# A change to a kernel

A Trainium2 kernel in raw Bass. Each change is traced through the code before it is run; then its result is given, and at the end why.

## The inputs

From the reference program:

~~~python
D_MODEL = 1024
BATCH = 1
SEQ = 1024
DEPTH = 1
DEC_BATCH = 8
DEC_SEQ = 8
PAST_LEN = 256
PAGE_SIZE = 128
H_DIFF = 4
HD_DIFF = 64
W_DIFF = H_DIFF * 2 * HD_DIFF
H_SB = 8
HD_SB = 64
W_SB = H_SB * HD_SB
N_BUCKETS = 32
MAX_DISTANCE = 128
Q_BLOCK = 128
PEER_HEADS = 8
PEER_KEYS = 128
PEER_TOPK = 16
PEER_KD = 128
N_EXPERTS = PEER_KEYS * PEER_KEYS
PEER_BLOCK = 256
EPS = 1e-6
IN_WIDTHS = (W_DIFF, W_DIFF, W_DIFF, W_SB, W_SB, W_SB, D_MODEL, D_MODEL)
W_IN = sum(IN_WIDTHS)
SPLIT_POINTS = tuple(sum(IN_WIDTHS[:i + 1]) for i in range(len(IN_WIDTHS) - 1))
kernel_name = "hybrid_diffattn_stickbreak_peer_step"
_drawn_inputs = setup_inputs
def setup_inputs(seed: int = 0) -> dict:
    key = jax.random.key(seed)
    ks = jax.random.split(key, 24)
    f32 = jnp.float32
    def nrm(k, shape, scale):
        return jax.random.normal(k, shape, f32) * scale
    n_pages = PAST_LEN // PAGE_SIZE
    n_used = DEC_BATCH * n_pages
    n_pool = n_used + (n_used + 3) // 4
    page_table = jax.random.permutation(ks[0], n_pool)[:n_used].reshape(DEC_BATCH, n_pages).astype(jnp.int32)
    return {
        "x_prompt": nrm(ks[1], (BATCH, SEQ, D_MODEL), 1.0),
        "x_sample": nrm(ks[2], (DEC_BATCH, DEC_SEQ, D_MODEL), 1.0),
        "cache_k_diff": nrm(ks[3], (DEPTH, n_pool, PAGE_SIZE, H_DIFF, 2 * HD_DIFF), 1.0),
        "cache_v_diff": nrm(ks[4], (DEPTH, n_pool, PAGE_SIZE, H_DIFF, 2 * HD_DIFF), 1.0),
        "cache_k_sb": nrm(ks[5], (DEPTH, n_pool, PAGE_SIZE, H_SB, HD_SB), 1.0),
        "cache_v_sb": nrm(ks[6], (DEPTH, n_pool, PAGE_SIZE, H_SB, HD_SB), 1.0),
        "page_table": page_table,
        "rel_bias": nrm(ks[7], (N_BUCKETS, H_DIFF), 0.5),
        "norm_mix": 1.0 + nrm(ks[8], (DEPTH, D_MODEL), 0.01),
        "w_in": nrm(ks[9], (DEPTH, D_MODEL, W_IN), D_MODEL ** -0.5),
        "lambda_q1": nrm(ks[10], (DEPTH, HD_DIFF), 0.1),
        "lambda_k1": nrm(ks[11], (DEPTH, HD_DIFF), 0.1),
        "lambda_q2": nrm(ks[12], (DEPTH, HD_DIFF), 0.1),
        "lambda_k2": nrm(ks[13], (DEPTH, HD_DIFF), 0.1),
        "subln_gain": 1.0 + nrm(ks[14], (DEPTH, 2 * HD_DIFF), 0.01),
        "w_proj_diff": nrm(ks[15], (DEPTH, W_DIFF, D_MODEL), W_DIFF ** -0.5),
        "w_proj_sb": nrm(ks[16], (DEPTH, W_SB, D_MODEL), W_SB ** -0.5),
        "w_out": nrm(ks[17], (DEPTH, D_MODEL, D_MODEL), D_MODEL ** -0.5),
        "norm_ffn": 1.0 + nrm(ks[18], (DEPTH, D_MODEL), 0.01),
        "peer_w_query": nrm(ks[19], (DEPTH, D_MODEL, PEER_HEADS * PEER_KD), D_MODEL ** -0.5),
        "peer_sub_keys": nrm(ks[20], (DEPTH, PEER_HEADS, 2, PEER_KEYS, PEER_KD // 2), (PEER_KD // 2) ** -0.5),
        "peer_u": nrm(ks[21], (DEPTH, N_EXPERTS, D_MODEL), D_MODEL ** -0.5),
        "peer_v": nrm(ks[22], (DEPTH, N_EXPERTS, D_MODEL), PEER_HEADS ** -0.5),
        "norm_final": 1.0 + nrm(ks[23], (D_MODEL,), 0.01),
    }
def setup_inputs(seed=0):
    import zlib
    import numpy as np
    out = dict(_drawn_inputs(seed))
    spreads = {}
    factors = {'norm_mix': 3.284,
     'lambda_q1': 6.052,
     'subln_gain': 21.727,
     'norm_ffn': 16.04,
     'norm_final': 33.849}
    for name, (base, spread) in spreads.items():
        noise = np.random.default_rng([zlib.crc32(name.encode()), seed]).standard_normal(out[name].shape)
        drawn = base * np.exp(spread * noise) if base else spread * noise
        out[name] = __import__('jax').numpy.asarray(drawn.astype(out[name].dtype))
    for name, factor in factors.items():
        out[name] = (out[name] * factor).astype(out[name].dtype)
    return out
~~~

## The kernel

This version passes the check below. Parts that the changes do not touch are left out, as marked.

~~~python
from contextlib import ExitStack
import numpy as np
import concourse.bass as bass
from concourse import mybir
F32 = mybir.dt.float32
U32 = mybir.dt.uint32
I32 = mybir.dt.int32
ALU = mybir.AluOpType
ACT = mybir.ActivationFunctionType
AX = mybir.AxisListType.X
ds = bass.ds
P = 128
D = 1024
KD = D // P
NPT = 8
NS = 64
SEQ = NPT * P
T = SEQ + NS
W_IN = 5120
CH = 512
NCH = W_IN // CH
HA = 4
HB = 8
NB_DEC = 8
TD = 8
SLAB = 512
SLAB_AT = SEQ - SLAB
LINE = SLAB + P
PAGES = 2
PAST = PAGES * P
KS = PAST + TD
PH = 8
TK = 16
NSLOT = PH * TK
LONG = 4
NPAIR = LONG * TK + (TK - LONG) * LONG
R = 9
NDG = 6
DIAG_AHEAD = 4
BEATS = 128
ULAG = 6
VLAG = 24
GROUP = 16
JOIN_0 = 2
# ... lines 45 to 51 stand in the diff
EPS = 1e-6
QA, KA, VA, QB, KB, VB, GA, GB = 0, 512, 1024, 1536, 2048, 2560, 3072, 4096
NEG = -1e30
LOWEST = -3.0e38
LAM_INIT = 0.2
RELW = 2 * SEQ
def distance_onehot():
    rel = (SEQ - 1) - np.arange(RELW)
    n = np.maximum(rel, 0)
    exact = BUCKETS // 2
    ratio = np.log(np.maximum(n, 1).astype(np.float32) / np.float32(exact)) / np.float32(np.log(MAXD / exact))
    large = np.minimum(exact + (ratio * (BUCKETS - exact)).astype(np.int32), BUCKETS - 1)
    bucket = np.where(n < exact, n, large)
    hot = np.zeros((BUCKETS + 2, RELW), np.float32)
    hot[bucket, np.arange(RELW)] = 1.0
    hot[BUCKETS, rel < 0] = 1.0
    hot[BUCKETS + 1, rel == 0] = 1.0
    return hot
def mask_rows():
    rows = np.zeros((BUCKETS + 2, HA + 1), np.float32)
    rows[BUCKETS, :] = NEG
    rows[BUCKETS + 1, HA] = NEG
    return rows
def build(nc, a, o):
    ctx = ExitStack()
    nc.disable_value_cache = True
    def dram(name, shape):
        return nc.dram_tensor(name, shape, F32, kind="Internal").ap()
    def semaphore(name):
        return ctx.enter_context(nc.semaphore(name))
    proj_d = dram("proj_d", (T, W_IN))
    attn_d = dram("attn_d", (NS, D))
    dist_d = dram("dist_d", (HA + 1, LINE))
    slab_d = dram("slab_d", (HA + 1, P, SLAB))
    x_all = [a["x_prompt"].rearrange("b s d -> (b s) d"), a["x_sample"].rearrange("b s d -> (b s) d")]
    w_in = a["w_in"][0].rearrange("(k p) n -> p k n", p=P)
    y_out = [o[0].rearrange("b s d -> (b s) d"), o[1].rearrange("b s d -> (b s) d")]
    kv_out = [[o[n].rearrange("l b s h e -> (l b s) (h e)") for n in group] for group in ((2, 3, 4, 5), (6, 7, 8, 9))]
    with ctx:
        ps = ctx.enter_context(nc.psum_tensor("ps", [P, 8, CH], F32))
        def both(b):
            return ps[:, b:b + 2, :].rearrange("p b c -> p (b c)")
        def keep(name, shape, dt=F32):
            return ctx.enter_context(nc.sbuf_tensor(name, shape, dt))
        ident = keep("ident", [P, P])
        gain_mix = keep("gain_mix", [P, D])
        gain_sub = keep("gain_sub", [P, P])
        neg_lam = keep("neg_lam", [P, 1])
        eps_t = keep("eps_t", [P, 1])
        subkT = keep("subkT", [P, PH, 2 * P])
        half_scale = keep("half_scale", [P, 2])
        keyT = keep("keyT", [P, KD, SEQ])
        val = keep("val", [P, NPT, D])
        gain_ffn = keep("gain_ffn", [P, D])
        gain_fin = keep("gain_fin", [P, D])
        xT_end = keep("xT_end", [P, KD, P + NS])
        s_out = semaphore("kv_out")
        s_gffn = semaphore("t_gain_ffn")
# ... lines 110 to 117 stand in the diff
            return slice(t * P, t * P + P) if t < NPT else slice(SEQ, T)
        def height(t):
            return P if t < NPT else NS
        def xT_of(t, k0, k1):
            if t < NPT - 1:
                first = (t + 1) * P
                return keyT[:, k0:k1, first:first + P]
            first = (t - NPT + 1) * P
            return xT_end[:, k0:k1, first:first + height(t)]
        def b_weights(j):
            return val[:, 3 + j, :].rearrange("p (k c) -> p k c", c=CH)
        def b_out(n):
            return val[:, NPT - 1, n * CH:(n + 1) * CH]
        def b_source(c, j):
            return w_in[:, 2 * j:2 * j + 2, c * CH:(c + 1) * CH]
        def projected(c, t):
            if c in KV_OF:
                rows = tile_rows(t) if t < NPT else slice(0, NS)
                return kv_out[t // NPT][KV_OF[c]][rows, :]
            return proj_d[tile_rows(t), c * CH:(c + 1) * CH]
        with ExitStack() as stage:
            def sb(name, shape, dt=F32):
                return stage.enter_context(nc.sbuf_tensor(name, shape, dt))
            WB = KD // 4
            NWR = 4
            xhi = sb("xhi", [P, KD, FIRST * P])
            xlo = sb("xlo", [P, KD, FIRST * P])
            whi = sb("whi", [P, 2, KD, CH])
            wlo = sb("wlo", [P, 2, KD, CH])
            wraw = sb("wraw", [P, NWR, WB, CH])
            pout = sb("pout", [P, 3, CH])
            xin = sb("xin", [P, 2, D])
            xn = [sb("xn", [P, D])[:], val[:, NPT - 1, :]]
            sq = val[:, 2, :]
            slab = val[:, 3:6, :].rearrange("p a (b c) -> p (a b) c", c=SLAB)
            hot = val[0:BUCKETS + 2, 6, 0:LINE]
# ... lines 154 to 160 stand in the diff
            diff = sb("diff", [P, 1])
            flip = sb("flip", [P, P])
            ssum = sb("ssum", [P, NPT + 1])
            rms = sb("rms", [P, NPT + 1])
            rstd = sb("rstd", [P, NPT + 1])
            s_x = [semaphore(f"p_x{n}") for n in range(2)]
            s_w = [semaphore(f"p_w{n}") for n in range(NWR)]
            s_sum = semaphore("p_sum")
            s_rms = semaphore("p_rms")
            s_rstd = semaphore("p_rstd")
            s_xn = semaphore("p_xn")
            s_xT = semaphore("p_xT")
            s_xhi = semaphore("p_xhi")
            s_xlo = semaphore("p_xlo")
            s_xc = semaphore("p_xc")
            s_whi = semaphore("p_whi")
            s_wlo = semaphore("p_wlo")
            s_mm = semaphore("p_mm")
            s_ev = semaphore("p_ev")
            s_st = [semaphore(f"p_st{n}") for n in range(3)]
            s_climb = semaphore("k_climb")
            s_gain = semaphore("c_gain")
            s_gsub = semaphore("c_gsub")
            s_lam = semaphore("c_lam")
            s_subk = semaphore("c_subk")
            s_tab = semaphore("c_tab")
            s_ident = semaphore("c_ident")
            s_eps = semaphore("c_eps")
            s_zero = semaphore("c_zero")
            s_dot = semaphore("c_dot")
            s_exp = semaphore("c_exp")
            s_link = semaphore("c_link")
            s_dist = semaphore("c_dist")
            s_dcopy = semaphore("c_dcopy")
            s_skT = semaphore("c_skT")
            s_skc = semaphore("c_skc")
            s_store = semaphore("c_store")
            s_flip = semaphore("k_flip")
            s_flipped = semaphore("k_flipped")
            s_slab = semaphore("k_slab")
            s_slab_out = semaphore("k_slab_out")
            s_kT = semaphore("k_kT")
            s_kTc = semaphore("k_kTc")
            NT = NPT + 1
            NSL = HA + 1
            NU = NCH * FIRST
            direct = [n for n in range(NU) if n // FIRST in (2, 5)]
            asked = [n for n in range(NU) if n // FIRST in (0, 3) and n % FIRST == 0]
            passing = [n for n in range(NU) if n not in direct and n not in asked]
            FLIP_AT = 3
            keyed = [n for n in range(NU) if n // FIRST in (1, 4)]
            def as_f32r(ap):
                return ap.bitcast(mybir.dt.float32r)
            def unit_out(n):
                c, t = n // FIRST, n % FIRST
                if n in passing:
                    return pout[:, passing.index(n) % 3, :]
                if n in asked:
                    return gain_fin[:, (c // 3) * CH:(c // 3 + 1) * CH]
                return val[:, t, (c // 3) * CH:(c // 3 + 1) * CH]
            with nc.Block() as block:
                def load_x(sp, t):
                    if t >= 2:
                        sp.wait_ge(s_xn, t - 1)
                    src = x_all[0][t * P:(t + 1) * P, :] if t < NPT else x_all[1]
                    sp.dma_start(xin[0:height(t), t % 2, :], src).then_inc(s_x[t % 2], 16)
                def load_w(sp, n):
                    c, q = n // 4, n % 4
                    if n >= NWR:
                        sp.wait_ge(s_wlo, n - NWR + 1)
                    sp.dma_start(wraw[:, n % NWR], w_in[:, q * WB:(q + 1) * WB, c * CH:(c + 1) * CH]).then_inc(s_w[n % NWR], 16)
                @block.sync
                def _(sp):
                    load_x(sp, 0)
# ... lines 235 to 242 stand in the diff
                    sp.wait_ge(s_store, 16)
                    sp.wait_ge(s_dot, 2)
                    sp.dma_start(gain_ffn[:], a["norm_ffn"][0:1, :].broadcast_to([P, D])).then_inc(s_gffn, 16)
                def load_climb(pool, j):
                    pool.dma_start(slab[:, j, :], bass.AP(tensor=dist_d.tensor, offset=j * LINE,
                                                          ap=[[1, P], [1, SLAB]])).then_inc(s_climb, 16)
                def store_slab(pool, j):
                    pool.wait_ge(s_slab, j + 1)
                    pool.dma_start(slab_d[j, :, :], slab[:, j, :]).then_inc(s_slab_out, 16)
                @block.gpsimd
                def _(pool):
                    pool.memset(ident[:], 0.0).then_inc(s_zero, 1)
                    pool.wait_ge(s_zero, 1)
                    pool.affine_select(out=ident[:], in_=ident[:], compare_op=ALU.not_equal, fill=1.0,
                                       base=0, pattern=[[-1, P]], channel_multiplier=1).then_inc(s_ident, 1)
                    pool.memset(eps_t[:], EPS).then_inc(s_eps, 1)
                    pool.memset(flip[:], 0.0).then_inc(s_flip, 1)
                    pool.wait_ge(s_flip, 1)
                    pool.affine_select(out=flip[:], in_=flip[:], compare_op=ALU.not_equal, fill=1.0,
                                       base=1 - P, pattern=[[1, P]], channel_multiplier=1).then_inc(s_flip, 1)
                    pool.memset(subkT[:], 0.0).then_inc(s_zero, 1)
                    pool.wait_ge(s_dcopy, 2)
                    pool.dma_start(dist_d[:, :], dist).then_inc(s_store, 16)
                    pool.wait_ge(s_store, 16)
                    for j in range(NSL):
                        load_climb(pool, j)
                    for n in range(NU):
                        c, t = n // FIRST, n % FIRST
                        if n not in asked:
                            pool.wait_ge(s_ev, n + 1)
                            m = pool.dma_start(projected(c, t), unit_out(n))
                            if n in passing:
                                m.then_inc(s_st[passing.index(n) % 3], 16)
                            else:
                                m.then_inc(s_out, 16)
                        if t == FIRST - 1 and 0 <= c - FLIP_AT - 1 < NSL:
                            store_slab(pool, c - FLIP_AT - 1)
                    for n in range(3):
                        pool.wait_ge(s_st[n], 16 * len(passing[n::3]))
                    pool.wait_ge(s_out, 16 * len(direct))
                    pool.wait_ge(s_slab_out, 16 * NSL)
                @block.vector
                def _(dve):
                    def norm(t):
                        rows = height(t)
                        dve.wait_ge(s_rms, t + 1)
                        nc.vector.reciprocal(rstd[0:rows, t:t + 1], rms[0:rows, t:t + 1]).then_inc(s_rstd, 1)
                        dve.wait_ge(s_rstd, t + 1)
                        if t >= 2:
                            dve.wait_ge(s_xT, 2 * (t - 1))
                        else:
                            dve.wait_ge(s_gain, 16)
                        nc.vector.scalar_tensor_tensor(out=xn[t % 2][0:rows, :], in0=xin[0:rows, t % 2, :],
                                                       scalar=rstd[0:rows, t:t + 1], in1=gain_mix[0:rows, :],
                                                       op0=ALU.mult, op1=ALU.mult).then_inc(s_xn, 1)
                    def split_x(t):
                        for g in range(2):
                            dst = slice(4 * g, 4 * g + 4), slice(t * P, t * P + P)
                            dve.wait_ge(s_xhi, 2 * t + g + 1)
                            src = ps[:, g, :].rearrange("p (k r) -> p k r", r=P)
                            nc.vector.tensor_tensor(as_f32r(xlo[:, dst[0], dst[1]]), src, xhi[:, dst[0], dst[1]],
                                                    ALU.subtract).then_inc(s_xlo, 1)
                    def split_w(n):
                        c, q = n // 4, n % 4
                        blocks = slice(q * WB, (q + 1) * WB)
                        if c >= 2:
                            dve.wait_ge(s_mm, FIRST * (c - 1))
                        dve.wait_ge(s_whi, n + 1)
                        nc.vector.tensor_tensor(as_f32r(wlo[:, c % 2, blocks, :]), wraw[:, n % NWR], whi[:, c % 2, blocks, :],
                                                ALU.subtract).then_inc(s_wlo, 1)
                    def take_slab(j):
                        dve.wait_ge(s_flipped, j + 1)
                        nc.vector.tensor_copy(slab[:, j, :], ps[:, 6 + j % 2, :]).then_inc(s_slab, 1)
                    def take_dist():
                        for n in range(2):
                            cols = slice(n * CH, min((n + 1) * CH, LINE))
                            dve.wait_ge(s_dist, n + 1)
                            nc.vector.tensor_copy(dist[:, cols], ps[0:HA + 1, 6 + n, 0:cols.stop - cols.start]).then_inc(s_dcopy, 1)
                    def take_sub_keys():
                        dve.wait_ge(s_skT, PH)
                        dve.wait_ge(s_zero, 2)
                        for half in range(2):
                            rows = slice(64 * half, 64 * half + 64)
                            nc.vector.tensor_copy(subkT[rows, :, half * P:(half + 1) * P],
                                                  both(6)[rows, :].rearrange("p (h n) -> p h n", n=P)).then_inc(s_skc, 1)
                    def lam_dots():
                        dve.wait_ge(s_lam, 64)
                        for n in range(2):
                            nc.vector.tensor_tensor_reduce(out=prod[:, n, :], in0=lams[:, 2 * n, :], in1=lams[:, 2 * n + 1, :],
                                                           scale=1.0, scalar=0.0, op0=ALU.mult, op1=ALU.add,
                                                           accum_out=dots[:, n:n + 1]).then_inc(s_dot, 1)
                    def lam():
                        dve.wait_ge(s_exp, 1)
                        nc.vector.tensor_tensor(diff[:], expd[:, 1:2], expd[:, 0:1], ALU.subtract).then_inc(s_link, 1)
                        dve.wait_ge(s_link, 1)
                        nc.vector.tensor_scalar_add(neg_lam[:], diff[:], -LAM_INIT).then_inc(s_link, 1)
                        dve.wait_ge(s_gsub, 16)
                        nc.vector.tensor_scalar_mul(gain_sub[:], gain_sub[:], 1.0 - LAM_INIT).then_inc(s_link, 1)
                        for m in range(2):
                            nc.vector.memset(half_scale[64 * m:64 * m + 64, m:m + 1], 0.125)
                            nc.vector.memset(half_scale[64 * m:64 * m + 64, 1 - m:2 - m], 0.0)
                    norm(0)
                    norm(1)
                    split_x(0)
# ... lines 347 to 358 stand in the diff
                            take_sub_keys()
                            lam_dots()
                        if 0 <= c - FLIP_AT - 1 < NSL:
                            take_slab(c - FLIP_AT - 1)
                    lam()
                @block.scalar
                def _(act):
                    def root(t):
                        rows = height(t)
                        act.wait_ge(s_x[t % 2], 16 * (t // 2 + 1))
                        nc.scalar.activation(sq[0:rows, :], xin[0:rows, t % 2, :], ACT.Square,
                                             accum_out=ssum[0:rows, t:t + 1]).then_inc(s_sum, 1)
                        act.wait_ge(s_sum, t + 1)
                        act.wait_ge(s_eps, 1)
                        nc.scalar.activation(rms[0:rows, t:t + 1], ssum[0:rows, t:t + 1], ACT.Sqrt,
                                             bias=eps_t[0:rows, :], scale=1.0 / D).then_inc(s_rms, 1)
                    def take_x(t):
                        rows = height(t)
                        for g in range(2):
                            act.wait_ge(s_xT, 2 * t + g + 1)
                            src = ps[:, g, :].rearrange("p (k r) -> p k r", r=P)[:, :, 0:rows]
                            if t < FIRST:
                                nc.scalar.copy(as_f32r(xhi[:, 4 * g:4 * g + 4, t * P:t * P + rows]), src).then_inc(s_xhi, 1)
                            else:
                                nc.scalar.copy(xT_of(t, 4 * g, 4 * g + 4), src).then_inc(s_xc, 1)
                    def high_w(n):
                        c, q = n // 4, n % 4
                        if c >= 2:
                            act.wait_ge(s_mm, FIRST * (c - 1))
                        act.wait_ge(s_w[n % NWR], 16 * (n // NWR + 1))
                        nc.scalar.copy(as_f32r(whi[:, c % 2, q * WB:(q + 1) * WB, :]), wraw[:, n % NWR]).then_inc(s_whi, 1)
                    def take(n):
                        act.wait_ge(s_mm, n + 1)
                        if n in passing and passing.index(n) >= 3:
                            k = passing.index(n)
                            act.wait_ge(s_st[k % 3], 16 * (k // 3))
                            if passing[k - 3] in keyed:
                                act.wait_ge(s_kT, keyed.index(passing[k - 3]) + 1)
                        nc.scalar.copy(unit_out(n), ps[:, n % 3 + 2, :]).then_inc(s_ev, 1)
                    def take_keys(n):
                        k, c, t = keyed.index(n), n // FIRST, n % FIRST
                        act.wait_ge(s_kT, k + 1)
                        nc.scalar.copy(keyT[:, 4 * (c // 3):4 * (c // 3) + 4, t * P:(t + 1) * P],
                                       ps[:, 5, :].rearrange("p (u r) -> p u r", r=P)).then_inc(s_kTc, 1)
                    act.dma_start(gain_mix[:], a["norm_mix"][0:1, :].broadcast_to([P, D])).then_inc(s_gain, 16)
                    act.dma_start(hot, a["distance_onehot"][:, SLAB_AT:SLAB_AT + LINE]).then_inc(s_tab, 16)
                    act.dma_start(table[0:BUCKETS, 0:HA], a["rel_bias"], allow_slow_non_contiguous=True).then_inc(s_tab, 16)
                    act.dma_start(table[0:BUCKETS, HA:HA + 1], a["mask_rows"][0:BUCKETS, HA:HA + 1],
                                  allow_slow_non_contiguous=True).then_inc(s_tab, 16)
                    act.dma_start(table[BUCKETS:BUCKETS + 2, :], a["mask_rows"][BUCKETS:BUCKETS + 2, :]).then_inc(s_tab, 16)
                    for c in range(2):
                        act.dma_start(subk[:, :, c, :], a["peer_sub_keys"][0, :, c].rearrange("h n e -> n h e")).then_inc(s_subk, 16)
                    for n, name in enumerate(("lambda_q1", "lambda_k1", "lambda_q2", "lambda_k2")):
                        act.dma_start(lams[:, n, :], a[name][0:1, :].broadcast_to([P, 64])).then_inc(s_lam, 16)
                    act.dma_start(gain_sub[:], a["subln_gain"][0:1, :].broadcast_to([P, P])).then_inc(s_gsub, 16)
                    root(0)
                    root(1)
# ... lines 416 to 422 stand in the diff
                    for n in range(NU):
                        take(n)
                        if FIRST <= n + 1 < NT:
                            take_x(n + 1)
                        if 2 < n + 3 < NT:
                            root(n + 3)
                        if n - 1 in keyed:
                            take_keys(n - 1)
                        if n % FIRST == FIRST - 1 and n // FIRST + 2 < NCH:
                            for q in range(4):
                                high_w(4 * (n // FIRST + 2) + q)
                    act.wait_ge(s_dot, 2)
                    nc.scalar.activation(expd[:], dots[:], ACT.Exp).then_inc(s_exp, 1)
                @block.tensor
                def _(pe):
                    def turn_x(t):
                        rows = height(t)
                        pe.wait_ge(s_xn, t + 1)
                        for g in range(2):
                            if 1 <= t <= FIRST:
                                pe.wait_ge(s_xlo, 2 * (t - 1) + g + 1)
                            elif t:
                                pe.wait_ge(s_xc, 2 * (t - 1 - FIRST) + g + 1)
                            for k in range(4):
                                kt = 4 * g + k
                                m = nc.tensor.transpose(ps[:, g, k * P:k * P + rows],
                                                        xn[t % 2][0:rows, kt * P:(kt + 1) * P], ident[0:rows, 0:rows])
                            m.then_inc(s_xT, 1)
                    def product(n):
                        c, t = n // FIRST, n % FIRST
                        if t == 0:
                            pe.wait_ge(s_wlo, 4 * c + 4)
                        if c == 0:
                            pe.wait_ge(s_xlo, 2 * t + 2)
                        if n >= 3:
                            pe.wait_ge(s_ev, n - 2)
                        k = 0
                        for xp, wp in ((xlo, whi), (xhi, wlo), (xhi, whi)):
                            for kt in range(KD):
                                m = nc.tensor.matmul(ps[:, n % 3 + 2, :], as_f32r(xp[:, kt, t * P:(t + 1) * P]),
                                                     as_f32r(wp[:, c % 2, kt, :]), start=(k == 0), stop=(k == 3 * KD - 1))
                                k += 1
                        m.then_inc(s_mm, 1)
                    def turn_keys(n):
                        k = keyed.index(n)
                        pe.wait_ge(s_ev, n + 1)
                        if k:
                            pe.wait_ge(s_kTc, k)
                        for q in range(4):
                            m = nc.tensor.transpose(ps[:, 5, q * P:(q + 1) * P], unit_out(n)[:, q * P:(q + 1) * P], ident[:])
                        m.then_inc(s_kT, 1)
                    def bias_lines():
                        pe.wait_ge(s_tab, 64)
                        for n in range(2):
                            cols = slice(n * CH, min((n + 1) * CH, LINE))
                            nc.tensor.matmul(ps[0:HA + 1, 6 + n, 0:cols.stop - cols.start], table[:], hot[:, cols],
                                             start=True, stop=True).then_inc(s_dist, 1)
                    def turn_sub_keys():
                        pe.wait_ge(s_dcopy, 2)
                        pe.wait_ge(s_subk, 32)
                        for h in range(PH):
                            nc.tensor.transpose(ps[:, 6 + h // 4, (h % 4) * P:(h % 4 + 1) * P],
                                                subk[:, h].rearrange("n c e -> n (c e)"), ident[:]).then_inc(s_skT, 1)
                    def flip_rows(j):
                        if j == 0:
                            pe.wait_ge(s_flip, 2)
                            pe.wait_ge(s_skc, 2)
                            pe.wait_ge(s_climb, 16 * NSL)
                        if j >= 2:
                            pe.wait_ge(s_slab, j - 1)
# ... lines 493 to 499 stand in the diff
                        if FIRST <= n + 1 < NT:
                            turn_x(n + 1)
                        if n - 1 in keyed:
                            turn_keys(n - 1)
                        if n % FIRST == FIRST - 1:
                            if c == 0:
                                bias_lines()
                            if c == 1:
                                turn_sub_keys()
                            if 0 <= c - FLIP_AT < NSL:
                                flip_rows(c - FLIP_AT)
        with ExitStack() as stage:
            def sb(name, shape, dt=F32):
                return stage.enter_context(nc.sbuf_tensor(name, shape, dt))
            ring = sb("t_ring", [P, R, D])
            big = sb("t_big", [P, 11, D])
            pTr = sb("t_pTr", [P, KD, P])
            o_sb = sb("t_o_sb", [P, D])
            xn_sb = sb("t_xn_sb", [P, D])
            acc = sb("t_acc", [P, 2, D])
            wkept = sb("t_wkept", [P, D])
            def slots(n, m):
                return big[:, n:m, :].rearrange("p a c -> p (a c)")
            near = big[:, 1, :].rearrange("p (u c) -> p u c", u=HA)
            far = sb("t_far", [P, HA])
            bmask = sb("t_bmask", [P, P])[:]
            z = big[:, 3:5, :]
            rest = big[:, 5:7, :]
            prob = big[:, 7:9, :]
            qz = slots(9, 11).rearrange("p (u m r) -> p u m r", m=2, r=P)
            x_sb = big[:, 0, :]
            sq = big[:, 8, :]
            wring = big[:, 3:7, :]
            mixed = big[:, 7, :]
            gates = slots(9, 11)
            q_sb = big[:, 8, :]
            keys_sb = slots(3, 5)
            left = slots(9, 11)
            cand = slots(7, 9)
            pick = slots(5, 7)
# ... lines 540 to 631 left out
            room_k = keyT[:].rearrange("p u k -> p (u k)")
# ... lines 633 to 665 left out
            d_mask = semaphore("d_mask")
            d_page = semaphore("d_page")
            d_val = [semaphore(f"d_val{n}") for n in range(2)]
            d_zero = semaphore("d_zero")
            d_qT = semaphore("d_qT")
            d_qTc = semaphore("d_qTc")
            d_blk = semaphore("d_blk")
            d_kT = semaphore("d_kT")
            d_kTc = semaphore("d_kTc")
            d_knew = semaphore("d_knew")
            d_S = semaphore("d_S")
            d_Sr = semaphore("d_Sr")
            d_act = semaphore("d_act")
            d_dve = semaphore("d_dve")
            d_prob = semaphore("d_prob")
            d_T = semaphore("d_T")
            d_Tc = semaphore("d_Tc")
            d_new = semaphore("d_new")
            d_pd = semaphore("d_pd")
            d_O = semaphore("d_O")
            d_Oc = semaphore("d_Oc")
            d_store = semaphore("d_store")
            A, B = slice(0, HA * 2 * TD), slice(HA * 2 * TD, P)
            KC = (P, P, TD)
            pools = [a[n][0].rearrange("n p h e -> n p (h e)") for n in
                     ("cache_k_diff", "cache_k_sb", "cache_v_diff", "cache_v_sb")]
            last_page = pools[0].shape[0] - 1
            def slots_of(e):
                return NSLOT // 2 if e == NPT else NSLOT
            def row_at(beat, lag):
                e, s = divmod(beat - BEATS - lag, BEATS)
                return (e, s) if 0 <= e <= NPT and s < slots_of(e) else None
            def u_at(beat):
                return row_at(beat, ULAG)
            def v_at(beat):
                return row_at(beat, ULAG + VLAG)
            def group_at(beat, lag):
                row = row_at(beat, ULAG + GROUP - 1 + lag)
                return (row[0], row[1] // GROUP) if row and row[1] % GROUP == 0 else None
            def weighed(e, g):
# ... lines 706 to 715 stand in the diff
            for n, b in enumerate(quarter_beats):
                quarters.setdefault(b, []).append(n)
            def beside_routing(unit):
                turn, b = divmod(quarter_beats[4 * unit], BEATS)
                ends = divmod(quarter_beats[4 * unit + 3], BEATS)
                assert not turn or (turn, b >= KEYS_AT) == (ends[0], ends[1] >= KEYS_AT)
                return turn > 0 and b >= KEYS_AT
            def units_before(turn, b):
                return sum(q < turn * BEATS + b for q in quarter_beats[::4])
            def bank_of(unit):
                return 2 * beside_routing(unit) + unit % 2
            def v_on_dve(e, s):
                n = slots_of(e)
                turn, b = divmod((e + 1) * BEATS + ULAG + VLAG + s, BEATS)
                if turn == 1 or e == 0 or (turn == 2 and b < KEYS_AT):
                    return not (turn == 1 and KEYS_AT <= b < BEATS - 4) or s % 3 == 0
                if s < 3 or s >= n - 3:
                    return True
                if turn > NPT:
                    return s % 2 == 0 if b > ULAG + NS else s % 3 == 0
                if MERGE_AT <= b < KEYS_AT:
                    return b not in PE_GAPS
                return (b < MERGE_AT or turn == 2) and s % 3 == 0
            order, place = [], {}
            for beat in range(LAST_BEAT):
                for kind, row in (("u", u_at(beat)), ("v", v_at(beat))):
                    if row:
                        place[kind, *row] = len(order)
                        order.append((kind, *row))
            v_place, v_count = {}, [0, 0]
            for kind, e, s in order:
                if kind == "v":
                    v_place[e, s] = v_count[v_on_dve(e, s)]
                    v_count[v_on_dve(e, s)] += 1
            def v_ends(e, on_dve):
                return 1 + max(v_place[e, s] for s in range(slots_of(e)) if v_on_dve(e, s) == on_dve)
            def v_first(e, s):
                return s == min(r for r in range(slots_of(e)) if not v_on_dve(e, r))
            def done_with(g):
                kind, e, s = order[g]
# ... lines 756 to 821 left out
            for pieces in (tile_pieces, sample_pieces):
                for b, piece in enumerate((("turn_o",), ("branch_a", 0), ("branch_a", 1), ("mix_a",),
                                           ("branch_b", 0), ("branch_b", 1), ("mix_b",), ("turn_m",),
                                           ("out", 0), ("out", 1), ("out", 2), ("out", 3), ("residual",),
                                           ("norm_x",), ("turn_x",), ("query", 0), ("query", 1), ("query", 2),
                                           ("query", 3), ("take_q",), ("turn_q",), ("key_scores", 0),
                                           ("key_scores", 1))):
                    at(MERGE_AT + b, *piece, of=pieces)
                for k in range(5):
                    for q in range(4):
                        at(KEYS_AT + 4 * k + q, "key", k, q, of=pieces)
                at(KEYS_AT + 20, "pair_1", of=pieces)
                for n in range(10):
                    at(KEYS_AT + 21 + n, f"pair_{n // 2 + 2}", n % 2, of=pieces)
                at(KEYS_AT + 31, "places", of=pieces)
                at(KEYS_AT + 32, "bits", of=pieces)
                for n in range(5):
                    at(KEYS_AT + 33 + n, "pick", n, of=pieces)
                at(KEYS_AT + 39, "choose", of=pieces)
                at(KEYS_AT + 40, "gate", of=pieces)
# ... lines 842 to 846 left out
            def pieces_at(beat):
                t, b = divmod(beat, BEATS)
# ... lines 849 to 852 left out
            def columns(t):
                return keyT[:, :, t * P:(t + 1) * P]
# ... lines 855 to 869 left out
            def turned_keys(t):
                return sum((2 if i >= FIRST else 0) + 2 + 12 * groups(i) + 8 for i in range(t)) + (2 if t >= FIRST else 0)
# ... lines 872 to 887 left out
            def sync_attend(sp, t):
                kw = width(t)
                if t >= FIRST:
                    if t >= 3:
                        sp.wait_ge(s_rmsy, t - 2)
                    if t > FIRST:
# ... lines 894 to 910 left out
                for n, col in enumerate((QA, QB) if t else ()):
                    if t >= FIRST:
# ... lines 913 to 925 left out
                if t >= FIRST:
# ... lines 927 to 1050 left out
            def pe_scores(pe, t, u, hf):
# ... lines 1052 to 1066 left out
                for c in range(0, kw, CH):
                    wide = min(CH, kw - c)
                    m = nc.tensor.matmul(scores_of(t, hf)[:, c:c + wide], qz[:, u, hf, :], keyT[:, u, c:c + wide],
                                         start=True, stop=True)
                m.then_inc(s_S[hf], 1)
            def pe_values(pe, t, u, hf):
# ... lines 1073 to 1075 left out
                if t >= FIRST:
                    pe.wait_ge(s_v, 32 * (t - FIRST + 1))
# ... lines 1078 to 1099 left out
            def pe_piece(pe, t, kind, *which):
                if kind == "keys":
                    if t >= FIRST:
                        pe.wait_ge(s_kin, 32 * (t - FIRST + 1))
# ... lines 1104 to 1146 left out
                elif kind == "turn_x":
# ... lines 1148 to 1221 left out
            def pe_quarter(pe, n):
                unit, j = divmod(n, 4)
                c, t = B_UNITS[unit]
                turn = quarter_beats[n] // BEATS
# ... lines 1226 to 1236 left out
            def pe_add(pe, e, s):
                n = out_rows(e)
                if v_first(e, s):
                    if e:
                        pe.wait_ge(s_yc, e)
                    if e < 2:
                        pe.wait_ge(s_bev, units_before(e + 1, KEYS_AT))
# ... lines 1244 to 1272 left out
            def act_piece(act, t, kind, *which):
                kw = 0 if is_sample(t) else width(t)
                if kind == "keys":
# ... lines 1276 to 1279 left out
                    for g in range(2 if t >= FIRST else 0):
                        act_take(act, keyT[:, 4 * g:4 * g + 4, tile(t)])
# ... lines 1282 to 1327 left out
                elif kind in ("turn_o", "turn_m", "turn_x", "turn_q"):
# ... lines 1329 to 1390 left out
            def act_quarter(act, n):
# ... lines 1392 to 1394 left out
                if g + 1 < len(B_GROUPS) and GROUP_OF[unit + 1] > g:
                    act.wait_ge(s_bq, n + 1)
                    act.dma_start(b_weights(j), b_source(B_GROUPS[g + 1][0], j)).then_inc(s_bw[j], 16)
# ... lines 1398 to 1419 left out
            def act_program(act):
                for beat in range(LAST_BEAT):
                    turn, b = divmod(beat, BEATS)
# ... lines 1423 to 1776 left out
            def joined_at(e):
                return slots_of(e) if e else (2 * BEATS + JOIN_0) - (BEATS + ULAG + VLAG)
# ... lines 1779 to 1793 left out
            def dve_program(dve):
                nc.vector.tensor_tensor(fold[:], ident[:, 0:NS], ident[:, NS:P], ALU.add).then_inc(s_fold, 1)
                for beat in range(LAST_BEAT):
                    turn, b = divmod(beat, BEATS)
                    if u_at(beat) and b != ULAG:
                        dve_dot(dve, *u_at(beat))
                    if (turn, b) == (2, JOIN_0):
# ... lines 1801 to 1849 left out
~~~

## The check

Each version is built for the chip and then run in the instruction-level simulator with its race detector on. The run must end, and the outputs must be finite and agree with the reference within bounds. A version can fail by a data race, a semaphore race, a deadlock, NaN or inf, wrong values, a read of memory that it has not written, or a refusal by the build. The simulator fills memory that was never written with NaN and refuses most reads of bytes that still belong to an earlier tile.

## Change 1, to the kernel above

~~~diff
--- before.py
+++ after.py
@@ -45,7 +45,7 @@
 MERGE_AT = 62
 PE_GAPS = (65, 68, 74, 75, 81)
 KEYS_AT = 85
-FIRST = 2
+FIRST = 1
 KV_OF = {1: 0, 2: 1, 4: 2, 5: 3}
 BUCKETS = 32
 MAXD = 128
@@ -110,8 +110,8 @@
         s_gfin = semaphore("t_gain_fin")
         s_bw = [semaphore(f"b_w{n}") for n in range(4)]
         B_TILES = range(FIRST, NPT + 1)
-        B_GROUPS = [(c, B_TILES) for c in (1, 2, 0, 4, 5, 3)]
-        B_GROUPS += [(c, B_TILES[:1]) for c in (6, 7, 8, 9)] + [(c, B_TILES[1:]) for c in (6, 7, 8, 9)]
+        B_GROUPS = [(c, B_TILES[:1]) for c in (1, 2, 0, 4, 5, 3, 6, 7, 8, 9)] + [(c, B_TILES[1:]) for c in (1, 2, 0, 4, 5, 3)]
+        B_GROUPS += [(c, B_TILES[1:2]) for c in (6, 7, 8, 9)] + [(c, B_TILES[2:]) for c in (6, 7, 8, 9)]
         B_UNITS = [(c, t) for c, tiles in B_GROUPS for t in tiles]
         GROUP_OF = [g for g, (c, tiles) in enumerate(B_GROUPS) for t in tiles]
         def tile_rows(t):
@@ -154,7 +154,7 @@
             lams = gain_ffn[:, 0:256].rearrange("p (n e) -> p n e", e=64)
             prod = gain_ffn[:, 256:384].rearrange("p (n e) -> p n e", e=64)
             dist = gain_ffn[0:HA + 1, 384:384 + LINE]
-            subk = keyT[:, :, 2 * P:3 * P].rearrange("p h (c e) -> p h c e", c=2)
+            subk = keyT[:, :, FIRST * P:(FIRST + 1) * P].rearrange("p h (c e) -> p h c e", c=2)
             table = sb("table", [BUCKETS + 2, HA + 1])
             dots = sb("dots", [P, 2])
             expd = sb("expd", [P, 2])
@@ -235,8 +235,8 @@
                     load_x(sp, 1)
                     for n in range(4 * NCH):
                         load_w(sp, n)
-                        if n >= 5 and n % 2 and (n - 1) // 2 < NT:
-                            load_x(sp, (n - 1) // 2)
+                        if n % 4 == 3 and n // 4 + 2 < NT:
+                            load_x(sp, n // 4 + 2)
                     sp.wait_ge(s_slab_out, 16 * NSL)
                     for j in range(4):
                         sp.dma_start(b_weights(j), b_source(B_GROUPS[0][0], j)).then_inc(s_bw[j], 16)
@@ -347,12 +347,8 @@
                     for c in range(NCH):
                         for q in range(4):
                             split_w(4 * c + q)
-                        if c == 0:
-                            split_x(1)
-                            norm(2)
-                        elif c <= 3:
-                            norm(2 * c + 1)
-                            norm(2 * c + 2)
+                        if c + 2 < NT:
+                            norm(c + 2)
                         if c == 1:
                             take_dist()
                         if c == 2:
@@ -416,7 +412,6 @@
                     for q in range(4):
                         high_w(q)
                     take_x(0)
-                    take_x(1)
                     root(2)
                     for q in range(4, 8):
                         high_w(q)
@@ -493,7 +488,6 @@
                         nc.tensor.matmul(ps[:, 6 + j % 2, :], flip[:], slab[:, j, :], start=True, stop=True).then_inc(s_flipped, 1)
                     pe.wait_ge(s_ident, 1)
                     turn_x(0)
-                    turn_x(1)
                     for n in range(NU):
                         c = n // FIRST
                         product(n)
@@ -706,10 +700,11 @@
                 return e * (NSLOT // GROUP) + g + 1
             LAST_BEAT = (NPT + 1) * BEATS + ULAG + VLAG + slots_of(NPT)
             NQ = 4 * len(B_UNITS)
-            quarter_beats = [b for b in range(2, MERGE_AT, 2)] + [b for b in range(MERGE_AT, KEYS_AT, 3)] + [b for b in range(KEYS_AT, KEYS_AT + 26)]
-            quarter_beats += [BEATS + b for b in range(MERGE_AT)] + [BEATS + b for b in range(MERGE_AT + 1, MERGE_AT + 20, 2)]
-            quarter_beats += [BEATS + b for b in range(KEYS_AT, KEYS_AT + 40)]
-            quarter_beats += sorted([2 * BEATS + b for b in range(JOIN_0 + 1, MERGE_AT)] + [2 * BEATS + b for b in (20, 30, 40)])
+            quarter_beats = [b for b in range(2, MERGE_AT, 2)] + [MERGE_AT + 9] + [b for b in range(KEYS_AT, KEYS_AT + 21)]
+            quarter_beats += sorted([BEATS + b for b in range(MERGE_AT)] + [BEATS + b for b in range(2, MERGE_AT, 2)] + [BEATS + b for b in (3, 5)])
+            quarter_beats += [BEATS + b for b in range(MERGE_AT + 1, MERGE_AT + 20, 2)]
+            quarter_beats += sorted([BEATS + b for b in range(KEYS_AT, KEYS_AT + 42)] + [BEATS + b for b in range(KEYS_AT + 1, KEYS_AT + 21, 2)])
+            quarter_beats += sorted([2 * BEATS + b for b in range(JOIN_0 + 1, MERGE_AT)] + [2 * BEATS + b for b in range(10, 61, 5)])
             quarter_beats += [2 * BEATS + b for b in range(MERGE_AT + 1, MERGE_AT + 20, 2)] + [2 * BEATS + b for b in range(KEYS_AT, KEYS_AT + 32)]
             assert len(quarter_beats) == NQ
             quarters = {}
~~~

### Trace

1. The diff, hunk by hunk.
 - `FIRST` 2 to 1: sizes `xhi`/`xlo`, `NU`, `passing`, `keyed`, and every `t >= FIRST` test.
 - `B_GROUPS`: the first tile takes all ten chunks, then six chunks of the rest, then the gate chunks split again.
 - `subk`: moves with `FIRST` inside `keyT`.
 - Sync `load_x`: new moments for `xin`, `s_x`.
 - Vector: `split_x(1)` goes, `norm(c + 2)` per chunk.
 - Scalar: `take_x(1)` leaves the preamble.
 - Tensor: `turn_x(1)` leaves the preamble.
 - `quarter_beats`: new schedule of the B quarters.

2. Unit lists with `FIRST = 1`. `NU` = 10, `direct` = [2, 5], `asked` = [0, 3], `passing` = [1, 4, 6, 7, 8, 9], `keyed` = [1, 4]. `pout` slots: units 1 and 7 share slot 0, 4 and 8 slot 1, 6 and 9 slot 2. `take(7)` waits `s_st[0]` 16 and `s_kT` 1; `take(8)` waits `s_st[1]` 16 and `s_kT` 2; `take(9)` waits `s_st[2]` 16. Each slot's former reader, DMA and transpose, is therefore covered. The pool tail waits 32 on each `s_st` and 32 on `s_out`, which equals its two stores each.

3. Does `subk` still collide with x or keys? It now lies in `keyT` columns 128 to 255. `xT_of(1, ...)` begins at (1+1)*128 = 256; tile 6 ends at 1024; tiles 7 and 8 go to `xT_end` 0:128 and 128:192. `take_keys` writes only t = 0, columns 0 to 127. The old position, 256 to 383, would have met tile 1's x, and the hunk moves it away. Closed.

4. Transposes into banks 0 and 1. `turn_x(0)` is in the preamble; in the loop `if FIRST <= n + 1 < NT` gives `turn_x(1)` after `product(0)` through `turn_x(8)` after `product(7)`. For t = 1 it waits `s_xlo` 1 and 2, written by `split_x(0)`, which itself follows `s_xhi`, so both readers of the banks are done. For t = 2 it waits `s_xc` 2*0+g+1, which is `take_x(1)`; for t = 8, `s_xc` 13 and 14 from `take_x(7)`. Scalar issues `take_x(n + 1)` after `take(n)`, so each is served once.

5. x loads. `n % 4 == 3` loads tile `n // 4 + 2`: n = 3 gives 2, n = 7 gives 3, n = 27 gives 8. `load_x(t)` waits `s_xn` t-1, so `xin[t % 2]` is free after `norm(t - 2)`; for t = 8 that is `norm(6)`. `root(t)` finishes before `norm(t)` through `s_rms`, so Scalar's read is also covered. `s_x[0]` gets one outstanding load at a time.

6. Can the four queues wait on one another? First trip: Scalar's `root(2)` needs `load_x(2)`, which follows `load_w(3)` and waits only `norm(0)`. Vector's c = 0 does `split_w(0..3)` and `norm(2)`, needing `s_xT` 2 from `turn_x(0)`. `product(0)` needs `s_wlo` 4 and `s_xlo` 2, both earlier in the Vector queue. Middle, c = 4: `norm(6)` needs `turn_x(4)` (after `product(3)`) and `root(6)` (Scalar n = 3); that root needs `load_x(6)` after `load_w(19)`, which waits `s_wlo` 16, the splits of c = 3. Last: `norm(8)` at c = 6 needs `turn_x(6)` and `root(8)` at Scalar n = 5; its load follows `load_w(27)`, waiting `s_wlo` 24, c = 5. No arrow points forward.

7. Side work. `bias_lines` runs after n = 0 and `take_dist` at c = 1; `turn_sub_keys` after n = 1 waits `s_dcopy` 2, and `take_sub_keys` is at c = 2. `flip_rows(j)` is at c = j+3; `take_slab(j)` and `store_slab(j)` come at j+4. `flip_rows(2)` at c = 5 waits `s_slab` 1, from Vector c = 4. Pool reaches unit 6's store after `store_slab(1)`, which depends on c = 5, before `take(9)`. Closed. `whi`/`wlo` reuse waits `s_mm` `FIRST * (c - 1)`, which is product c-2. Product banks 2 to 4 rotate with `s_ev` n-2.

8. B count. `len(B_UNITS)`: 10 + 7*6 + 4 + 6*4 = 80, so `NQ` = 320. `quarter_beats`: turn 0 has 30 + 1 + 21 = 52; turn 1 has 62 + 30 + 2 + 10 = 104, then 42 + 10 = 52; turn 2 has 59 + 11 + 10 = 80, then 32. The total is 320, so the assertion holds. Do units straddle a bank change? The boundaries 52, 156, 208 and 288 are all multiples of 4, so `beside_routing`'s assertion holds and a unit keeps one bank.

9. Do products arrive before use? Tile 1's 40 quarters end at turn 0, beat 93; its chunks 1, 2, 0, 4, 5, 3 end at beat 48, before turn 1. Turn 1 ends with unit 51, so all six attention chunks of all tiles are done. Units 52 to 55, tile 2's gates, are 16 quarters starting at turn 2 beat 3, well before `MERGE_AT` = 62. Gates of tiles 3 to 8 finish at turn 2, beat 116.

10. Does keyT lose x too early? Keys of tile t fill columns t*128, which hold x of tile t-1. Tile 1's keys land on the `subk` columns, long read. Tile 2's keys, in turn 2, land on x of tile 1, whose last unit is in turn 0. Tile 3's keys land on x of tile 2, whose last unit is 55, early in turn 2. The remaining x tiles are needed until turn 2 ends, and keys reach those in `keyT` only from turn 4 on. `val` tiles 3 to 6 hold weights until turn 2 and `val` tile 1 is free.

11. Single-tile groups change weights on every unit. `act.wait_ge(s_bq, n + 1)` precedes the next `b_weights(j)` load, so the buffer is read first; `GROUP_OF[unit + 1]` is reached only with a later group. Two quarters per beat occur, as turn 2 already had at beats 20, 30 and 40, and the list form of `quarters` holds both.

12. Tile 1 now takes the `t >= FIRST` path in turn 1. `s_kin` and `s_v` thresholds are 32*(1-1+1) = 32, and `turned_keys` counts its two transposes from `FIRST`. The proj_d and kv waits of `sync_attend` and of the gate loads are left out, as are the waits of scores against banks 2 and 3 after beat 126. Those lines cannot be settled; the printed parts are parametrised by `FIRST` and by `B_UNITS`. PE adds guard banks 0 and 1 with `units_before(e + 1, KEYS_AT)`, recomputed from the new list; the Trainium skill states that two engines on one bank and quadrant collide, so that wait matters.

13. Weighing. No printed line yields a fault: counts, assertions, waits and overlays agree. The riskiest new access is tile 2's keys over tile 1's x in `keyT`, closed by tile 1's units all lying in turn 0, with the matching risk of `subk` closed by its moved columns. What remains is an unseen wait in the tail tied to the old order, which could hang or race. The forecast is a pass.

Verdict before the run: it passes the check (chance of passing: 73 in 100).

### Result

The version passed the check. It also gave the right result on a Trainium2 chip.

## Why change 1 passed

A near version failed with a data race:

~~~text
RaceCondition: Single-core race (core 0)
WRITE(keyT) without proper synchronization with prior op WRITE(keyT) that updates c_subk to 16, but this WRITE only waited on c_subk >= 0. The prior op is SDMA packets on HWDGE queue of Activation (qActDynamicHW) engines 0,1,2,3,4,5,6,7,8,9,10,11,12,13,14,15 (#5 on engine 0).
Prior Instruction I-406 : ACT DMACopy out=[dt.float32@keyT_set+256:[[8192, 128], [1024, 8], [1, 64]]] in=[dt.float32@in_peer_sub_keys_set:[[64, 128], [16384, 8], [1, 64]]] queue=qActDynamicHW mode=Copy oob_is_err=True cce_op=AluOpType.bypass single_packet=False ant_dge_precooked=True  update:S[c_subk]+=16
[cut]
~~~

From that version to this one:

~~~diff
--- before.py
+++ after.py
@@ -155,5 +155,5 @@
             prod = gain_ffn[:, 256:384].rearrange("p (n e) -> p n e", e=64)
             dist = gain_ffn[0:HA + 1, 384:384 + LINE]
-            subk = keyT[:, :, 2 * P:3 * P].rearrange("p h (c e) -> p h c e", c=2)
+            subk = keyT[:, :, FIRST * P:(FIRST + 1) * P].rearrange("p h (c e) -> p h c e", c=2)
             table = sb("table", [BUCKETS + 2, HA + 1])
             dots = sb("dots", [P, 2])
~~~

The easiest place to break was the temporary home of the sub-keys inside `keyT`. With `FIRST` = 1, tile 1's transposed x goes through `xT_of`, `first = (t + 1) * P`, into columns 256 to 383; `take_keys` uses only columns 0 to 127. Columns 128 to 255 stay free in this stage, and `subk = keyT[:, :, FIRST * P:(FIRST + 1) * P]` selects them.

The near version kept `2 * P:3 * P`. Its message names the prior write as a Scalar-queue DMA into `keyT_set+256` from `in_peer_sub_keys_set`. The later write is not identified; it is likely the Scalar copy in `take_x(1)`. That copy waits on `s_xT`; the printed `s_subk` wait is Tensor's `pe.wait_ge(s_subk, 32)`, in `turn_sub_keys` after chunk 1, which comes after `take_x(1)` is due. Issuing both from Scalar does not help: by the Trainium skill's page on DMA, data is known to have landed only at the full semaphore count. That page and the message give the deciding rule.

In the passing kernel before the change, `FIRST` = 2 protected the old columns: `keyT` received x from tile 2 on, at column 384, and keys in 0 to 255.

The trace in hindsight. The forecast was right. Step 3 decided it: it placed tile 1's x at 256, the keys at 0 to 127 and `subk` at 128 to 255, and saw that the old columns would collide. That is the near version's fault, which the passing version does not have.

The 80 units and 320 quarters hold, as do the boundaries 52, 156, 208 and 288.

Steps 10, 11 and 12 rested partly on left-out lines: when each tile's keys are written, the rest of `act_quarter`, and the waits in `sync_attend` and the scores. The pass settles those doubts for the simulator, and the correct chip run agrees.

To carry over. When a constant that partitions a shared buffer changes, recompute every overlay placed in that buffer by a literal offset. Check that a DMA-filled overlay has a completion wait before any other engine write to the same columns.
